# A change to a kernel

A Trainium2 kernel in raw Bass. Each change is traced through the code before it is run; then its result is given, and at the end why.

## The inputs

From the reference program:

~~~python
D_MODEL = 1024
BATCH = 1
SEQ = 256
DEPTH = 2
N_MIXERS = 2
N_A_LAYERS = (DEPTH + 1) // 2
N_B_LAYERS = DEPTH // 2
EPS = 1e-6
D_FF = ((8 * D_MODEL // 3 + 127) // 128) * 128
A_DK = 128
A_DV = 128
A_HEADS = D_MODEL // A_DK
A_CONV = 4
A_CHUNK = 64
B_HD = 64
B_HEADS = D_MODEL // B_HD
B_KV_HEADS = 4
B_WINDOW = 128
B_BLOCK = 128
DEPTH_2 = 1
HEAD_DIM = 64
ATTN_Q_HEADS = D_MODEL // (2 * HEAD_DIM)
ATTN_KV_HEADS = ATTN_Q_HEADS // 4
ATTN_GROUP = ATTN_Q_HEADS // ATTN_KV_HEADS
ATTN_WIDTH = ATTN_Q_HEADS * HEAD_DIM
KV_WIDTH = ATTN_KV_HEADS * HEAD_DIM
WINDOW = 128
BLOCK = 128
ROPE_THETA = 500000.0
ROT_DIM = HEAD_DIM // 4
RWKV_HEADS = D_MODEL // (2 * HEAD_DIM)
RWKV_WIDTH = RWKV_HEADS * HEAD_DIM
DECAY_RANK = 64
ICLR_RANK = 64
GATE_RANK = 128
N_BRANCH = 2
D_FF_2 = 4 * D_MODEL
PLE_DIM = 256
NORM_EPS = 1e-6
GN_EPS = 64e-5
O_Q = 0
O_K = O_Q + ATTN_WIDTH
O_V = O_K + KV_WIDTH
O_RWKV = O_V + KV_WIDTH
O_GATE = O_RWKV + RWKV_COLS
_drawn_inputs = setup_inputs
def setup_inputs(seed=0):
    out = dict(first_inputs(seed))
    for name, value in second_inputs(seed + 1).items():
        if name != "x":
            out[name + "_2"] = value
    return out
def setup_inputs(seed=0):
    import zlib
    import numpy as np
    out = dict(_drawn_inputs(seed))
    spreads = {}
    factors = {'ffn1_norm': 3.741,
     'ffn2_norm': 4.946,
     'a_out_norm': 4.998,
     'b_sinks': 8.577,
     'q_norm_2': 8.0,
     'k_norm_2': 8.0,
     'sink_2': 8.0,
     'w2_2': 4.435,
     'k_k_2': 4.038,
     'k_a_2': 3.266,
     'lnx_w_2': 3.857,
     'lnx_b_2': 8.0,
     'norm_ple_2': 26.328,
     'b_b_in': 6.519,
     'b_b_out': 6.877}
    for name, (base, spread) in spreads.items():
        noise = np.random.default_rng([zlib.crc32(name.encode()), seed]).standard_normal(out[name].shape)
        drawn = base * np.exp(spread * noise) if base else spread * noise
        out[name] = __import__('jax').numpy.asarray(drawn.astype(out[name].dtype))
    for name, factor in factors.items():
        out[name] = (out[name] * factor).astype(out[name].dtype)
    return out
~~~

## The kernel

This version passes the check below. Parts that the changes do not touch are left out, as marked.

~~~python
import numpy as np
import concourse.bass as bass
from concourse import mybir
F32 = mybir.dt.float32
F32R = mybir.dt.float32r
U32 = mybir.dt.uint32
ALU = mybir.AluOpType
ACT = mybir.ActivationFunctionType
AX = mybir.AxisListType
P = 128
T = 256
NB = T // P
D = 1024
KD = D // P
# ... lines 15 to 18 left out
EPS = 1e-6
# ... lines 20 to 34 left out
    where, cols = {}, 0
# ... lines 36 to 39 left out
CONST_AT, CONST_COLS = _places(CONST_PARTS)
# ... lines 41 to 59 left out
        for half in (0, 8):
# ... lines 61 to 83 left out
ROWS_A = {}
ROWS_B = {}
# ... lines 86 to 90 left out
        ROWS_A[name] = (at, n)
# ... lines 92 to 105 left out
PIECE_OF, FILL_OF, COUNT_OF = {}, {}, {}
# ... lines 107 to 125 left out
class Chain:
    def __init__(self, eng, sem):
        self.eng, self.sem, self.n, self.turn = eng, sem, 0, 0
    def __call__(self, ins):
        self.n += 1
        ins.then_inc(self.sem, 1)
# ... lines 132 to 149 left out
def build(nc, A, out, stop=None):
# ... lines 151 to 155 left out
    xT = fixed.take("xT", [P, KD, T])
    cst = fixed.take("cst", [P, CONST_COLS])
    msk = fixed.take("msk", [P, MASK_COLS], mybir.dt.uint8)
    cols = fixed.take("cols", [P, 2 * P])
    bcast = fixed.take("bcast", [P, 40])
    p_hi = fixed.take("p_hi", [P, 2, T], F32R)
    p_lo = fixed.take("p_lo", [P, 2, T], F32R)
    ba_raw = fixed.take("ba_raw", [P, KD, 16])
    small = fixed.take("small", [P, 64])
    scratch_at = fixed.at
    sq = fixed.take("sq", [P, KD, T])
    rstd = fixed.take("rstd", [P, T])
    full3 = fixed.take("full3", [P, 3, 2, T])
    h_at = fixed.at
    h_hi = fixed.take("h_hi", [P, KD, T], F32R)
    h_lo = fixed.take("h_lo", [P, KD, T], F32R)
# ... lines 172 to 186 left out
        a, b = CONST_AT[name]
        return cst[:, a:b]
    def mask8(name):
# ... lines 190 to 195 stand in the diff
    ident = constant("ident")
    ones = constant("ones")
    ones_head = constant("ones_head")
    eps_col = cst[:, CONST_AT["tiny"][0]:CONST_AT["tiny"][0] + 1]
    one_col = cst[:, CONST_AT["tiny"][0] + 3:CONST_AT["tiny"][0] + 4]
    D_ps = nc.alloc_psum_tensor("dense_ps", [P, 4, 512], F32)
    M_ps = nc.alloc_psum_tensor("mixer_ps", [P, 4, 512], F32)
    sems = {}
    def sem(name):
        if name not in sems:
            sems[name] = nc.alloc_semaphore(name)
        return sems[name]
# ... lines 208 to 211 left out
    lo_ready = sem("lo_ready")
    piece_used = sem("piece_used")
    half_filled = sem("half_filled")
# ... lines 215 to 220 stand in the diff
    rstd_ready = sem("rstd_ready")
    h_ready = sem("h_ready")
    h_rounded, cols_ready = sem("h_rounded"), sem("cols_ready")
# ... lines 224 to 229 left out
    gated = {"gu0": ("ffn1_w_gu", 0), "gu1": ("ffn2_w_gu", 0), "gu2": ("ffn1_w_gu", 1), "gu3": ("ffn2_w_gu", 1)}
    downs = {"down0": ("ffn1_w_down", 0), "down1": ("ffn2_w_down", 0), "down2": ("ffn1_w_down", 1),
             "down3": ("ffn2_w_down", 1)}
# ... lines 233 to 240 stand in the diff
               "ffn2": ["gu2", "down2"], "mixer_b": ["b_in", "b_out"], "ffn3": ["gu3", "down3"],
               "hybrid": ["in2", "up_attn", "up_rwkv", "out2"], "ffn4": ["ff1", "ff2"],
               "ple": ["ple", "ple_gate"]}
    jobs = [j for s in STAGES for j in jobs_of.get(s, [])]
# ... lines 245 to 258 stand in the diff
        chunk_of[j] = n_chunks
# ... lines 260 to 275 stand in the diff
        else:
            eng.wait_ge(piece_used, PIECE_OF[job] + pieces_of[job])
    HEAD_PIECES = [PIECE_OF["b_in"] + i for i in range(4)] + [PIECE_OF["in2"] + i for i in range(2)]
# ... lines 279 to 319 left out
    def banks(first, n, tensor=None):
# ... lines 321 to 325 left out
    a_graw, a_sq, a_ss, a_ln, a_rs, a_norm = (sem(f"a_{n}") for n in ("graw", "sq", "ss", "ln", "rs", "norm"))
# ... lines 327 to 346 left out
    def inverse_pe(pe, nt_of, x, xt, y, ready, batch, last, beside=lambda lv: None):
# ... lines 348 to 382 left out
    def inverse_act(act, y, batch, beside=lambda lv: None):
# ... lines 384 to 389 left out
    def inverse_dve(dve, nt_of, x, xt, batch, last, beside=lambda lv: None):
# ... lines 391 to 584 left out
        f0 = FILL_OF["a_in"]
# ... lines 586 to 588 left out
        def square(g, which):
            c = (2, 0)[which] + g
            act.wait_ge(a_silu, c + 1)
            act.activation(SQ_A[g][:, 4 * which:4 * which + 4, :], qkv[:, 4 * c:4 * c + 4, :], ACT.Square).then_inc(a_sq, 1)
# ... lines 593 to 714 left out
        f0 = FILL_OF["a_in"]
# ... lines 716 to 817 left out
        link(dve.scalar_tensor_tensor(out=gate(G_LOG), in0=gate(SOFT), scalar=-1.0, in1=over_free(small[:, 0:8], 2),
                                      op0=ALU.mult, op1=ALU.mult))
# ... lines 820 to 940 left out
    def att_masks_kept(act, masks):
        act.activation(masks["ident"][:, :], ident, ACT.Copy)
        for i, name in enumerate(masks["names"]):
            last = act.activation(masks["band"][:, i, :], constant(name), ACT.Copy)
        last.then_inc(att_mask, 1)
# ... lines 946 to 1038 left out
    def mixer_b_dve(dve, link, narrow, splits, split_act, before_norm, by_rms):
        f0 = FILL_OF["b_in"]
        def body(c, q):
            ps = D_ps[:, 2 * ((f0 + q) % 2):2 * ((f0 + q) % 2) + 2, :].rearrange("p a (k t) -> p (a k) t", t=T)
# ... lines 1043 to 1053 left out
        f0 = FILL_OF["b_out"]
        for e in range(2):
            wait_half(dve, "b_out", e)
            for k in range(4):
                ps = D_ps[:, 2 * ((f0 + e) % 2) + k // 2, T * (k % 2):T * (k % 2) + T]
# ... lines 1059 to 1066 left out
    gts = m.take("gts", [P, 16, T])
# ... lines 1068 to 1088 left out
    masks_c = {"ident": mm.take("ident_c", [P, P], F32R), "band": mm.take("band_c", [P, 2, T], F32R),
# ... lines 1090 to 1122 left out
    def y_c(i):
        return l_dec[:, 1, i, :]
    def y_sq(i):
# ... lines 1126 to 1131 stand in the diff
    mg_hi = m.take("mg_hi", [P, KD, T], F32R)
    mg_lo = m.take("mg_lo", [P, KD, T], F32R)
    rw_hi = m.take("rw_hi", [P, 4, T], F32R)
# ... lines 1135 to 1137 left out
    ple_gate = m.take("ple_gate", [P, KD, T])
# ... lines 1139 to 1145 left out
    c_sq, c_ss, c_rs, c_qk, c_rot, c_qkv, c_vturn = (sem(f"c_{n}") for n in ("sq", "ss", "rs", "qk", "rot", "qkv", "vturn"))
# ... lines 1147 to 1158 left out
    RT = 4
    def quarter_banks(n):
        return (M_ps if n % 2 == 0 else D_ps)[:, 2:4, :]
# ... lines 1162 to 1168 stand in the diff
    def hybrid_pe(pe, run_narrow, wide):
        f0 = FILL_OF["in2"]
        base_ = len(groups_b)
        scores, turned_, values = att_pe_steps(pe, groups_c, qk, qk, v_tok_c, buf_c, base_, masks_c, places_c(), 1)
# ... lines 1173 to 1178 left out
        def rates(part, d, to):
            p_ = slice(64 * part, 64 * part + 64)
            for i in range(4):
# ... lines 1182 to 1189 stand in the diff
            if (c, kt) == (3, 5):
                pe.wait_ge(c_qk, 1)
                five(constant("rotate"), qk).then_inc(c_rot, 1)
# ... lines 1193 to 1195 left out
            if 0 <= n < 4 and kt == 1:
                if n == 0:
                    pe.wait_ge(c_qkv, 1)
                    pe.wait_ge(att_mask, masks_c["at"])
# ... lines 1200 to 1213 left out
            if (c, kt) == (8, 6):
                pe.wait_ge(dense_drained, 2 + f0 + 8)
# ... lines 1216 to 1218 left out
        pe.wait_ge(dense_drained, 2 + f0 + COUNT_OF["in2"])
# ... lines 1220 to 1376 left out
        mean(RT - 1)
        wide("up_attn", ao_hi_c, ao_lo_c, None, lambda k: variance(RT - 1) if k == 0 else None)
# ... lines 1379 to 1385 stand in the diff
        for c, (a, b) in enumerate(Z_ROWS):
            pool.wait_ge(dense_drained, 2 + FILL_OF["in2"] + 2 + c)
            pool.tensor_tensor(zs[:, a:b, :], zp[:, a:b, 0:T], zp[:, a:b, 2:T + 2], ALU.add).then_inc(c_sum, 1)
# ... lines 1389 to 1395 left out
        pool.wait_ge(r_free, 1)
        pool.tensor_copy(x_r[:, :, :], over_mid(ident, 8))
# ... lines 1398 to 1404 stand in the diff
            a, b = Z_ROWS[part]
            act.wait_ge(c_sum, part + 1)
# ... lines 1407 to 1411 left out
        def rates(order, which, d, tensor, bank):
            act.wait_ge(c_lora, order)
            for i in range(4):
                last = act.activation((l_dec, a_lr)[which][:, d, i, :],
                                      tensor[:, bank + i // 2, T * (i % 2):T * (i % 2) + T], ACT.Sigmoid,
                                      bias=column(("w0_2", "a0_2")[which], 4 * d + i))
            last.then_inc(c_lsig, 1)
        def gates_(c):
# ... lines 1420 to 1426 stand in the diff
        splits(1)
        act.wait_ge(c_ss, 1)
        for i, (a, b) in enumerate([(0, 2), (2, 4), (4, 5)]):
            last = act.activation(sq[:, a:b, :].rearrange("p k t -> p (k t)"), M_ps[:, i, 0:T * (b - a)], ACT.Ln,
                                  bias=eps_col, scale=1.0 / 64)
        link(last)
        act.activation(sq[:, 0:5, :], sq[:, 0:5, :], ACT.Exp, scale=-0.5).then_inc(c_rs, 1)
# ... lines 1434 to 1465 left out
        act.activation(small_r[:, 32:40], small_r[:, 32:40], ACT.Exp, scale=DECAY_RATE).then_inc(r_dec, 1)
        def of_tile(name, i):
            at_ = (ROWS_A[name][0] if name in ROWS_A else P + ROWS_B[name][0]) + i
            return cols[:, at_:at_ + 1]
        def key_square(i):
            if i:
                act.wait_ge(r_ops, i)
            act.activation(kk_rs[:, :], z_row(1, i), ACT.Square, scale=of_tile("k_k_2", i)).then_inc(r_sqk, 1)
            act.activation(kd1[:, :, :], a_lr[:, :, i, :], ACT.Identity, scale=of_tile("k_a_2", i),
                           bias=small_r[:, 40 + i:41 + i]).then_inc(r_kd, 1)
        def key_root(i):
            act.wait_ge(r_ssm, i + 1)
            link(act.activation(kk_rs[:, :], kk_rs[:, :], ACT.Ln, scale=2.0 ** 24))
            act.activation(kk_rs[:, :], kk_rs[:, :], ACT.Exp, scale=-0.5,
                           bias=cst[:, CONST_AT["tiny"][0] + 2:CONST_AT["tiny"][0] + 3]).then_inc(r_rk, 1)
# ... lines 1481 to 1497 left out
        def y_root(i):
            act.wait_ge(r_var, i + 1)
            link(act.activation(y_sq(i), M_ps[:, 3, 0:T], ACT.Ln, scale=1.0 / 64,
                                bias=cst[:, CONST_AT["tiny"][0] + 1:CONST_AT["tiny"][0] + 2]))
            act.activation(y_sq(i), y_sq(i), ACT.Exp, scale=-0.5).then_inc(r_rv, 1)
        def inverse(i):
            more = i + 1 < RT
            def beside(lv):
# ... lines 1506 to 1533 left out
        act.wait_ge(dense_drained, 2 + FILL_OF["in2"] + COUNT_OF["in2"])
# ... lines 1535 to 1543 left out
    def hybrid_dve(dve, link, narrow, splits, split_act, by_rms):
        f0 = FILL_OF["in2"]
        def keep(c, q):
            ps = D_ps[:, 2 * ((f0 + q) % 2):2 * ((f0 + q) % 2) + 2, :].rearrange("p a (k t) -> p (a k) t", t=T)
            if c == 0:
                dve.tensor_tensor(qk[:, 0:4, :], ps, by_rms(4), ALU.mult).then_inc(dense_drained, 1)
            elif c == 1:
                dve.tensor_tensor(qk[:, 4, :], ps[:, 0, :], rstd[:, :], ALU.mult)
                dve.tensor_tensor(v_c[:, 0, :], ps[:, 1, :], rstd[:, :], ALU.mult)
                dve.tensor_tensor(zp[:, 0:2, 1:T + 1], ps[:, 2:4, :], by_rms(2), ALU.mult).then_inc(dense_drained, 1)
            else:
                dve.tensor_tensor(zp[:, 4 * c - 6:4 * c - 2, 1:T + 1], ps, by_rms(4),
                                  ALU.mult).then_inc(dense_drained, 1)
# ... lines 1557 to 1559 left out
        def drained(c):
# ... lines 1561 to 1564 left out
            ps = D_ps[:, 2 * ((f0 + c) % 2):2 * ((f0 + c) % 2) + 2, :].rearrange("p a (k t) -> p (a k) t", t=T)
            dve.tensor_tensor(gts[:, 4 * c - 20:4 * c - 16, :], ps, by_rms(4), ALU.mult).then_inc(dense_drained, 1)
# ... lines 1567 to 1572 left out
            if part == 3:
                last.then_inc(c_shift, 1)
        mu = ROWS_A["shift_mu_2"][0]
# ... lines 1576 to 1585 stand in the diff
        dve.scalar_tensor_tensor(out=qk[:, 0:4, :], in0=qk[:, 0:4, :], scalar=column("q_norm_2"), in1=sq[:, 0:4, :],
                                 op0=ALU.mult, op1=ALU.mult)
        dve.scalar_tensor_tensor(out=qk[:, 4, :], in0=qk[:, 4, :], scalar=column("k_norm_2"), in1=sq[:, 4, :],
# ... lines 1589 to 1619 left out
        both = small_r[:, 16:32].rearrange("p (c b) -> p c b", b=2)
        dve.tensor_tensor(small_r[:, 32:40], both[:, :, 0], both[:, :, 1], ALU.add)
        k_a = ROWS_A["k_a_2"][0]
        dve.tensor_scalar(small_r[:, 40:44], cols[:, k_a:k_a + 4], -1.0, 1.0, ALU.mult, ALU.add).then_inc(r_free, 1)
        def of_tile(name, i):
            at_ = (ROWS_A[name][0] if name in ROWS_A else P + ROWS_B[name][0]) + i
# ... lines 1626 to 1632 left out
        def scans(i):
            if i:
                dve.wait_ge(r_ex, i)
            for d in range(2):
                for b in range(NB):
                    at_ = 16 + 2 * (4 * d + i) + b
# ... lines 1639 to 1781 left out
        def product_of(job, e):
            acc = M_ps if job == "up_rwkv" else D_ps
            pair = 2 * ((FILL_OF[job] + e) % 2)
            return acc[:, pair:pair + 2, :].rearrange("p a (k t) -> p (a k) t", t=T)
        split_act(zs[:, 0:2, :], rw_hi[:, 0:2, :], rw_lo[:, 0:2, :]).then_inc(r_split, 1)
        split_act(zs[:, 2:4, :], rw_hi[:, 2:4, :], rw_lo[:, 2:4, :]).then_inc(r_split, 1)
        splits(1)
        dve.wait_ge(r_split, 2)
        for e in range(2):
            wait_half(dve, "up_attn", e)
            k4 = slice(4 * e, 4 * e + 4)
            dve.tensor_tensor(merged[:, k4, :], product_of("up_attn", e), gts[:, k4, :], ALU.mult).then_inc(dense_drained, 1)
        splits(2)
        dve.wait_ge(dense_drained, 2 + FILL_OF["up_attn"] + 2)
        for e in range(2):
            wait_half(dve, "up_rwkv", e)
            for k in (4 * e, 4 * e + 2):
                k2 = slice(k, k + 2)
                ins = dve.tensor_tensor(branch[:, k2, :], product_of("up_rwkv", e)[:, k % 4:k % 4 + 2, :],
                                        gts[:, 8 + k:10 + k, :], ALU.mult)
                if k % 4:
                    ins.then_inc(dense_drained, 1)
                    dve.wait_ge(dense_drained, 2 + FILL_OF["up_rwkv"] + e + 1)
# ... lines 1805 to 1807 left out
                split_act(merged[:, k2, :], mg_hi[:, k2, :], mg_lo[:, k2, :]).then_inc(m_ready, 1)
# ... lines 1809 to 1811 left out
    def ple_act(act, link, splits):
        splits(5)
        f0 = FILL_OF["ple_gate"]
        for e in range(2):
            wait_half(act, "ple_gate", e)
            ps = D_ps[:, 2 * ((f0 + e) % 2):2 * ((f0 + e) % 2) + 2, :].rearrange("p a (k t) -> p (a k) t", t=T)
# ... lines 1818 to 1829 stand in the diff
            link(dve.tensor_tensor(ple_gate[:, k4, :], ple_gate[:, k4, :], ple_out[:, k4, :], ALU.mult))
            dve.tensor_tensor(xT[:, k4, :], xT[:, k4, :], ple_gate[:, k4, :], ALU.add).then_inc(x_final, 1)
    with nc.Block() as block:
        @block.sync
        def _(sp):
# ... lines 1835 to 1850 left out
            def load_gated(job):
# ... lines 1852 to 1858 left out
                first = 1 if p0 == 0 else 0
# ... lines 1860 to 1900 left out
            def load_rows(names_, loaded=in_loaded):
# ... lines 1902 to 1905 left out
                count = 0
                for name in names_:
                    which, at, n = rows_of(name)
# ... lines 1909 to 1919 left out
                    if name in ("q_norm_2", "k_norm_2"):
                        for s in range(2):
                            sp.dma_start(rows[at:at + 1, which, 64 * s:64 * s + 64], A[name]).then_inc(in_loaded, 16)
# ... lines 1923 to 1928 left out
                    sp.dma_start(rows[at:at + n, which, :], flat.rearrange("(r e) -> r e", e=P)).then_inc(loaded, 16)
# ... lines 1930 to 1959 left out
        def _(pe):
# ... lines 1961 to 1964 left out
            def narrow(job):
                p0, f0 = PIECE_OF[job], FILL_OF[job]
                h0 = h_before(stage_of[job])
                def chunk(j, turn, first=False, beside=lambda c, r: None):
                    pair = (f0 + j) % 2
                    pe.wait_ge(dense_drained, f0 + j + 1 + 2 * turn)
                    for r in range(2):
                        p = p0 + 2 * j + r
                        pe.wait_ge(lo_ready, p + 1 + 4 * turn)
                        for k in range(4):
                            kt = 4 * r + k
                            if first and kt % 2 == 0:
                                pe.wait_ge(h_ready, h0 + kt // 2 + 1)
                            for nt in range(4):
                                def part(w):
                                    return w[:, p % 2, 512 * k + P * nt:512 * k + P * nt + P]
                                o = D_ps[:, 2 * pair + nt // 2, T * (nt % 2):T * (nt % 2) + T]
                                last = three(o, part(w_hi), part(w_lo), h_hi[:, kt, :], h_lo[:, kt, :],
                                             start=kt == 0 and nt % 2 == 0, stop=kt == KD - 1 and nt % 2 == 1)
# ... lines 1984 to 1990 stand in the diff
            def run_narrow(job, beside=None, after_two=lambda: None):
                n = COUNT_OF[job]
# ... lines 1993 to 2002 left out
                    chunk(done, t)
                    chunk(done + 1, t)
# ... lines 2005 to 2015 stand in the diff
                    if ready:
                        pe.wait_ge(ready[0], ready[1] + r + 1)
                    final = r == n - 1
                    order = [(k, nt) for k in range(2) for nt in range(8)]
                    if final:
                        order = [(k, nt) for nt in range(8) for k in range(2)]
                    for k, nt in order:
                        kt = 2 * r + k
                        pair = (f0 + nt // 4) % 2
                        o = acc[:, 2 * pair + nt % 4 // 2, T * (nt % 2):T * (nt % 2) + T]
                        w0 = 1024 * k + P * nt
                        last = three(o, w_hi[:, p % 2, w0:w0 + P], w_lo[:, p % 2, w0:w0 + P],
                                     mh[:, kt, :], ml[:, kt, :],
                                     start=kt == 0 and nt % 2 == 0, stop=kt == 2 * n - 1 and nt % 2 == 1)
                        if final and k == 1 and nt == 3:
# ... lines 2031 to 2044 stand in the diff
            for k in (0, 4):
                for b in range(NB):
# ... lines 2047 to 2050 left out
            def rest_turned():
                pe.wait_ge(in_loaded, 16 * IN_DMAS - 16)
                pe.wait_ge(x_ready, 1)
# ... lines 2054 to 2059 left out
            for s in STAGES[1:-1]:
# ... lines 2061 to 2066 left out
                elif s == "mixer_a":
                    mixer_a_pe(pe, run_narrow, wide)
                elif s == "mixer_b":
                    mixer_b_pe(pe, run_narrow, wide)
# ... lines 2071 to 2078 stand in the diff
                for k in range(4 * e, 4 * e + 4):
                    for b in range(NB):
                        last = pe.transpose(M_ps[:, 2 * e + b, P * (k % 4):P * (k % 4) + P],
                                            xT[:, k, P * b:P * b + P], ident)
# ... lines 2083 to 2098 stand in the diff
                elif s == "mixer_a":
                    mixer_a_pool(pool)
                elif s == "hybrid":
                    hybrid_pool(pool)
        @block.scalar
        def _(act):
            link = Chain(act, sem("act_chain"))
# ... lines 2106 to 2120 left out
            def splits(n):
                n = min(n, n_pieces - ahead[0])
                def turn(t):
                    for q in range(4):
                        split_hi(t, q)
                repeat(act, n // 4, turn)
                ahead[0] += n // 4 * 4
                for _ in range(n % 4):
                    split_hi()
                    ahead[0] += 1
# ... lines 2131 to 2165 left out
                    ahead[0] += 2
            def norm(stage):
                n = NORM[stage]
# ... lines 2169 to 2181 stand in the diff
                        name, c0 = NORM_COL[stage]
                        if stage == "ffn0" and half:
                            act.wait_ge(dense_drained, 2)
                        for k in range(4 * half, 4 * half + 4):
# ... lines 2186 to 2204 stand in the diff
                    splits(1)
            act.preload_act_table_set(LN_EXP)
            splits(1)
            act.wait_ge(start_turned, 2)
            act.activation(xT[:, 4:8, :], D_ps[:, :, 0:T], ACT.Copy).then_inc(dense_drained, 2)
            for s in STAGES[1:-1]:
                norm(s)
                if s in ("ffn0", "ffn1", "ffn2", "ffn3", "ffn4"):
# ... lines 2213 to 2217 left out
                    def body_relu(c):
# ... lines 2219 to 2224 left out
                        last.then_inc(dense_drained, 1)
                        act.wait_ge(dense_drained, 2 + f0 + c + 1)
                        for b in range(2):
                            act.activation(act2[:, b, :, :], act2[:, b, :, :], ACT.Square).then_inc(act_ready, 1)
# ... lines 2229 to 2248 left out
        def _(dve):
            link = Chain(dve, sem("dve_chain"))
            ahead = [0]
            def split_lo(turn=0, q=0):
# ... lines 2253 to 2262 left out
                dve.tensor_tensor(w_lo[:, p % 2, :], raw[:, p % RAW_SLOTS, :], w_hi[:, p % 2, :].bitcast(F32),
                                  ALU.subtract).then_inc(lo_ready, 1)
            def splits(n):
                n = min(n, n_pieces - ahead[0])
                def turn(t):
                    for q in range(4):
                        split_lo(t, q)
                repeat(dve, n // 4, turn)
                ahead[0] += n // 4 * 4
                for _ in range(n % 4):
                    split_lo()
                    ahead[0] += 1
# ... lines 2275 to 2310 left out
            def split_act(full, hi, lo):
                link(dve.tensor_copy(hi, full))
                return dve.tensor_tensor(lo, full, hi.bitcast(F32), ALU.subtract)
            def times_w(stage, halves=(0, 1)):
                name, c0 = NORM_COL[stage]
                turn_ = [st for st in STAGES if st in LATE_SCALE].index(stage)
                for j in [2 * e + i for e in halves for i in range(2)]:
                    dve.wait_ge(h_rounded, 4 * turn_ + j + 1)
                    for k in (2 * j, 2 * j + 1):
# ... lines 2320 to 2357 stand in the diff
                dve.wait_ge(dense_drained, 2 + fill_before(stage) + e + 1)
                times_w(stage, (e,))
            def next_stage(s):
                return STAGES[STAGES.index(s) + 1]
            def residual(job, scale):
                f0 = FILL_OF[job]
                for e in range(2):
                    pair = 2 * ((f0 + e) % 2)
                    wait_half(dve, job, e)
# ... lines 2367 to 2372 stand in the diff
                        before_norm(next_stage(stage_of[job]), e)
            def by_rms(n):
                return over_mid(rstd[:, :], n)
            dve.wait_ge(start_turned, 1)
            n0 = ROWS_A["ffn1_norm"][1]
            dve.tensor_copy(cols[:, 0:n0], M_ps[:, 2, T:T + n0]).then_inc(cols_ready, 1)
            dve.tensor_copy(xT[:, 0:4, :], M_ps[:, :, 0:T]).then_inc(x_ready, 1)
            dve.wait_ge(x_ready, 1)
            dve.wait_ge(cols_ready, 1)
# ... lines 2382 to 2385 left out
            def rest_kept():
                dve.wait_ge(start_turned, 3)
                dve.tensor_copy(cols[:, n0:N_ROWS_A], M_ps[:, 2, T + n0:T + N_ROWS_A])
                dve.tensor_copy(cols[:, P:P + N_ROWS_B], M_ps[:, 3, T:T + N_ROWS_B]).then_inc(cols_ready, 1)
# ... lines 2390 to 2400 stand in the diff
                    up, down = jobs_of[s]
                    f0, c0 = FILL_OF[up], chunk_of[up]
                    def body(c, q):
# ... lines 2404 to 2406 left out
                        dve.tensor_tensor(full2[:, q, :, :], upper, by_rms(2), ALU.mult).then_inc(dense_drained, 1)
                        dve.wait_ge(dense_drained, 2 + f0 + c + 1)
# ... lines 2409 to 2411 left out
                        split_act(full2[:, q, :, :], g_hi[:, k, :], g_lo[:, k, :]).then_inc(g_ready, 1)
                    def body_square(c):
                        for b in range(2):
# ... lines 2415 to 2417 left out
                            split_act(full2[:, b, :, :], g_hi[:, k, :], g_lo[:, k, :]).then_inc(g_ready, 1)
# ... lines 2419 to 2440 left out
            if STAGES[-2] != "ple":
                dve.wait_ge(dense_drained, 2 + FILL_OF[jobs[-1]] + 2)
# ... lines 2443 to 2462 left out
~~~

## The check

Each version is built for the chip and then run in the instruction-level simulator with its race detector on. The run must end, and the outputs must be finite and agree with the reference within bounds. A version can fail by a data race, a semaphore race, a deadlock, NaN or inf, wrong values, a read of memory that it has not written, or a refusal by the build. The simulator fills memory that was never written with NaN and refuses most reads of bytes that still belong to an earlier tile. The race detector takes semaphore waits and drains, with what follows from them, as order. Queue order serves between TensorE's matmuls and transposes, except in the row-tile case below; on another engine it does not order a compute instruction's write after an earlier compute instruction's read, whatever the distance. It also counts as data races, when nothing orders them, two engines on one PSUM bank and 32-partition quadrant, reads included; two matmuls from different row tiles of one tiling mode into one bank and quadrant; and two Pool instructions in which different Q7 cores both read or both write the same 16 partitions, the cores being counted from each operand's start partition. A wait on an engine's compute instruction covers its earlier compute instructions. Most reads of SBUF or PSUM bytes last written under another tensor's name are refused, padding included.

## Change 1, to the kernel above

~~~diff
--- before.py
+++ after.py
@@ -190,6 +190,8 @@
         a, b = MASK_AT[name]
         return msk[:, a:b]
     def column(name, i=0):
+        if name == "both":
+            return small[:, 48 + i:49 + i]
         if name in ROWS_A:
             return cols[:, ROWS_A[name][0] + i:ROWS_A[name][0] + i + 1]
         return cols[:, P + ROWS_B[name][0] + i:P + ROWS_B[name][0] + i + 1]
@@ -215,6 +217,8 @@
     dense_drained = sem("dense_drained")
     sq_ready = sem("sq_ready")
     sq_folded = sem("sq_folded")
+    sq_half = sem("sq_half")
+    norm_mixed = sem("norm_mixed")
     sq_summed = sem("sq_summed")
     gate_scaled = sem("gate_scaled")
     ss_ready = sem("ss_ready")
@@ -233,8 +237,8 @@
     others = {"a_in": "a_w_in", "a_out": "a_w_out", "b_in": "b_w_in", "b_out": "b_w_out", "in2": "w_in_2",
               "up_attn": "w_up_attn_2", "up_rwkv": "w_up_rwkv_2", "out2": "w_out_2", "ff1": "w_ff1_2",
               "ff2": "w_ff2_2", "ple": "w_ple_2", "ple_gate": "w_ple_gate_2"}
-    STAGES = ["start", "ffn0", "mixer_a", "ffn1", "ffn2", "mixer_b", "ffn3", "final_norm", "hybrid",
-              "ffn4", "ple", "finish"]
+    STAGES = ["start", "ffn0", "mixer_a", "ffn1", "ffn2", "mixer_b", "ffn3", "hybrid", "ffn4",
+              "ple", "finish"]
     if stop:
         STAGES = STAGES[:STAGES.index(stop) + 1] + ["finish"]
     jobs_of = {"ffn0": ["gu0", "down0"], "mixer_a": ["a_in", "a_out"], "ffn1": ["gu1", "down1"],
@@ -245,14 +249,14 @@
     kind_of = {n: k for n, k, _ in JOBS}
     pieces_of = {n: 2 * c if k == "narrow" else c for n, k, c in JOBS}
     n_pieces = PIECE_OF[jobs[-1]] + pieces_of[jobs[-1]] if jobs else 0
-    NORM = {"ffn0": 0, "mixer_a": 1, "ffn1": 2, "ffn2": 3, "mixer_b": 4, "ffn3": 5, "final_norm": 6,
-            "hybrid": 7, "ffn4": 8, "ple": 9}
+    NORM = {"ffn0": 0, "mixer_a": 1, "ffn1": 2, "ffn2": 3, "mixer_b": 4, "ffn3": 5, "hybrid": 6,
+            "ffn4": 8, "ple": 9}
     NORM_COL = {"ffn0": ("ffn1_norm", 0), "mixer_a": ("mix_norm", 0), "ffn1": ("ffn2_norm", 0),
                 "ffn2": ("ffn1_norm", 8), "mixer_b": ("mix_norm", 8), "ffn3": ("ffn2_norm", 8),
-                "final_norm": ("final_norm", 0), "hybrid": ("norm_mix_2", 0), "ffn4": ("norm_ffn_2", 0),
+                "hybrid": ("both", 0), "ffn4": ("norm_ffn_2", 0),
                 "ple": ("norm_ple_2", 0)}
     BEFORE = {"mixer_a": "down0", "ffn1": "a_out", "ffn2": "down1", "mixer_b": "down2", "ffn3": "b_out",
-              "final_norm": "down3", "ffn4": "out2", "ple": "ff2"}
+              "hybrid": "down3", "ffn4": "out2", "ple": "ff2"}
     chunk_of = {}
     n_chunks = 0
     for j in ("gu0", "gu1", "gu2", "gu3", "ff1"):
@@ -260,16 +264,20 @@
         n_chunks += COUNT_OF[j]
     LATE_SCALE = [s for s in STAGES if s in ("ffn0", "ffn1", "ffn2", "mixer_b", "ffn3", "hybrid", "ffn4")]
     SPLIT_AHEAD = LATE_SCALE + ["mixer_a"]
+    FOLDED = [n for s in STAGES if s in LATE_SCALE for n in ([6, 7] if s == "hybrid" else [NORM[s]])]
+    SQ_BEFORE = {}
+    count = 0
+    for s in STAGES[1:-1]:
+        SQ_BEFORE[s] = count
+        count += 4 if s == "hybrid" else 2 if s in LATE_SCALE else 1
     stage_of = {j: s for s, js in jobs_of.items() for j in js}
     wide_jobs = [n for n, k, _ in JOBS if k == "wide"]
     x_ready = sem("x_ready")
     x_final = sem("x_final")
-    def x_ready_at(stage):
-        return 1 if stage == "ffn0" else 2
     def fill_before(stage):
         return FILL_OF[BEFORE[stage]] if stage in BEFORE else None
     def h_before(stage):
-        return 4 * (NORM[stage] - (NORM[stage] > NORM["final_norm"]))
+        return 4 * (NORM[stage] - (NORM[stage] > NORM["hybrid"]))
     def wait_half(eng, job, e):
         if e == 0:
             eng.wait_ge(half_filled, wide_jobs.index(job) + 1)
@@ -1126,6 +1134,8 @@
         return a_lr[:, 0, i, :]
     def bonus(i):
         return a_lr[:, 1, i, :]
+    sq_w = gts[:, 0:8, :]
+    rs_x, eps_x, mean_w = full3[:, 0, 0, :], full3[:, 0, 1, :], full3[:, 1, 0, :]
     m = Map(nc, arena + 16 * T * 4, end)
     merged = m.take("merged", [P, KD, T])
     branch = m.take("branch", [P, KD, T])
@@ -1162,7 +1172,7 @@
     def z_row(k, i):
         return zs[:, 4 * k + i, :]
     def load_lora(act):
-        act.wait_ge(x_ready, 2)
+        act.wait_ge(dense_drained, 2 + FILL_OF["in2"])
         act.dma_start(lora[0:64, :, :], A["w2_2"][0].rearrange("d r c -> r d c")).then_inc(lora_loaded, 16)
         act.dma_start(lora[64:128, :, :], A["a2_2"][0].rearrange("d r c -> r d c")).then_inc(lora_loaded, 16)
         act.dma_start(g2w[:, :], A["g2_2"][0]).then_inc(lora_loaded, 16)
@@ -1182,8 +1192,17 @@
                 last = pe.matmul(to[:, i // 2, T * (i % 2):T * (i % 2) + T], lora[p_, d, P * i:P * i + P],
                                  zs[p_, 12, :], start=True, stop=True)
             last.then_inc(c_lora, 1)
+        def norms():
+            first = 2 * FOLDED.index(6)
+            for which, src in enumerate((sq, sq_w)):
+                pe.wait_ge(sq_summed, first + 2 * which + 2)
+                o = M_ps[:, which, 0:T]
+                pe.matmul(o, ones, src[:, 0, :], start=True, stop=False)
+                pe.matmul(o, ones, src[:, 4, :], start=False, stop=True).then_inc(ss_ready, 1)
         def beside_input(c, kt):
             n = c - 4
+            if (c, kt) == (1, 1):
+                norms()
             if (c, kt) == (2, 6):
                 pe.wait_ge(c_sq, 1)
                 five(ones_head, sq).then_inc(c_ss, 1)
@@ -1379,7 +1398,7 @@
         wide("up_rwkv", rw_hi, rw_lo, (r_split, 0))
         wide("out2", mg_hi, mg_lo, (m_ready, 0))
     def hybrid_pool(pool):
-        pool.wait_ge(x_ready, 2)
+        pool.wait_ge(dense_drained, 2 + FILL_OF["in2"])
         pool.memset(zp[:, :, 0:1], 0.0)
         pool.memset(zp[:, :, T + 1:T + 2], 0.0).then_inc(c_edge, 1)
         pool.wait_ge(c_edge, 1)
@@ -1398,7 +1417,6 @@
         pool.tensor_copy(xt_r[:, :, :], over_mid(ident, 8)).then_inc(r_init, 1)
     def hybrid_act(act, link, narrow, splits):
         load_lora(act)
-        att_masks_kept(act, masks_c)
         f0, p0 = FILL_OF["in2"], PIECE_OF["in2"]
         weights, turned_kept = att_act_steps(act, groups_c, small_c, buf_c, len(groups_b), places_c())
         def rows_scaled(part):
@@ -1420,7 +1438,15 @@
             act.wait_ge(dense_drained, 2 + f0 + 5 + c + 1)
             g4 = gts[:, 4 * c:4 * c + 4, :]
             act.activation(g4, g4, ACT.Sigmoid)
-        splits(2)
+        splits(1)
+        act.wait_ge(ss_ready, NORM["hybrid"] + 1)
+        link(act.activation(rs_x[:, :], M_ps[:, 0, 0:T], ACT.Ln, bias=eps_col, scale=1.0 / D))
+        act.activation(rs_x[:, :], rs_x[:, :], ACT.Exp, scale=-0.5).then_inc(rstd_ready, 1)
+        act.wait_ge(norm_mixed, 1)
+        link(act.activation(rstd[:, :], mean_w[:, :], ACT.Ln))
+        act.activation(rstd[:, :], rstd[:, :], ACT.Exp, scale=-0.5).then_inc(rstd_ready, 1)
+        att_masks_kept(act, masks_c)
+        splits(1)
         splits(2)
         act.wait_ge(dense_drained, 2 + f0 + 2)
         act.activation(sq[:, 0:5, :], qk[:, :, :], ACT.Square).then_inc(c_sq, 1)
@@ -1576,10 +1602,19 @@
         dve.tensor_scalar(small[:, 16:16 + ZT], cols[:, mu:mu + ZT], 0.5, None, ALU.mult)
         dve.tensor_scalar(small[:, 32:32 + ZT], cols[:, mu:mu + ZT], -1.0, 1.0, ALU.mult, ALU.add).then_inc(c_mu, 1)
         splits(1)
+        dve.wait_ge(rstd_ready, NORM["hybrid"] + 1)
+        dve.wait_ge(ss_ready, NORM["hybrid"] + 2)
+        link(dve.tensor_scalar(eps_x, M_ps[:, 0, 0:T], EPS / D, EPS * EPS, ALU.mult, ALU.add))
+        dve.scalar_tensor_tensor(out=mean_w, in0=M_ps[:, 1, 0:T], scalar=1.0 / D, in1=eps_x, op0=ALU.mult,
+                                 op1=ALU.add).then_inc(norm_mixed, 1)
+        dve.wait_ge(rstd_ready, NORM["hybrid"] + 2)
         drained(0)
         splits(1)
         splits(1)
         drained(1)
+        for k in range(KD):
+            dve.scalar_tensor_tensor(out=xT[:, k, :], in0=xT[:, k, :], scalar=column("final_norm", k), in1=rs_x,
+                                     op0=ALU.mult, op1=ALU.mult)
         splits(1)
         splits(1)
         dve.wait_ge(c_rs, 1)
@@ -1818,12 +1853,14 @@
             act.activation(ple_gate[:, 4 * e:4 * e + 4, :], ps, ACT.Sigmoid).then_inc(p_gate, 1)
     def ple_dve(dve, link, splits, norm):
         f0 = FILL_OF["ple"]
+        norm("ple")
+        splits(2)
         for e in range(2):
             wait_half(dve, "ple", e)
-            ps = D_ps[:, 2 * ((f0 + e) % 2):2 * ((f0 + e) % 2) + 2, :].rearrange("p a (k t) -> p (a k) t", t=T)
+            ps = M_ps[:, 2 * ((f0 + e) % 2):2 * ((f0 + e) % 2) + 2, :].rearrange("p a (k t) -> p (a k) t", t=T)
             dve.tensor_copy(ple_out[:, 4 * e:4 * e + 4, :], ps).then_inc(dense_drained, 1)
-        norm("ple")
-        splits(4)
+        splits(2)
+        dve.wait_ge(dense_drained, 2 + f0 + 2)
         for e in range(2):
             dve.wait_ge(p_gate, e + 1)
             k4 = slice(4 * e, 4 * e + 4)
@@ -1984,7 +2021,7 @@
                             if k < 3:
                                 beside(j, kt)
                         last.then_inc(piece_used, 1)
-                        if first and r and stage_of[job] in LATE_SCALE:
+                        if first and r and stage_of[job] in LATE_SCALE and job != "in2":
                             norm(stage_of[job])
                         beside(j, 4 * r + 3)
                 return chunk
@@ -2005,11 +2042,11 @@
                 repeat(pe, (n - done) // 2, turn)
                 for c in range(done + (n - done) // 2 * 2, n):
                     chunk(c, 0)
-            def wide(job, mh, ml, ready=None, beside=lambda k: None):
+            def wide(job, mh, ml, ready=None, beside=lambda k: None, midway=lambda: None):
                 p0, f0, n = PIECE_OF[job], FILL_OF[job], COUNT_OF[job]
-                acc = M_ps if job == "up_rwkv" else D_ps
-                if job != "up_rwkv":
-                    pe.wait_ge(dense_drained, f0 if job == "out2" else f0 + 2)
+                acc = M_ps if job in ("up_rwkv", "ple") else D_ps
+                if job not in ("up_rwkv", "ple"):
+                    pe.wait_ge(dense_drained, f0 if job in ("out2", "ple_gate") else f0 + 2)
                 for r in range(n):
                     p = p0 + r
                     pe.wait_ge(lo_ready, p + 1)
@@ -2031,14 +2068,27 @@
                             last.then_inc(half_filled, 1)
                         if not final and k == 0 and nt == 7:
                             beside(kt)
+                        if final and k == 1 and nt == 3:
+                            midway()
                     last.then_inc(piece_used, 1)
                     beside(2 * r + 1)
             def norm(stage):
                 if stage == "ffn0":
                     pe.wait_ge(const_loaded, 16)
-                pe.wait_ge(sq_summed, 2 * NORM[stage] + 2)
-                pe.matmul(M_ps[:, 0, 0:T], ones, sq[:, 0, :], start=True, stop=False)
-                pe.matmul(M_ps[:, 0, 0:T], ones, sq[:, 4, :], start=False, stop=True).then_inc(ss_ready, 1)
+                if stage in LATE_SCALE:
+                    pe.wait_ge(sq_summed, 2 * FOLDED.index(NORM[stage]) + 2)
+                    pe.matmul(M_ps[:, 0, 0:T], ones, sq[:, 0, :], start=True, stop=False)
+                    pe.matmul(M_ps[:, 0, 0:T], ones, sq[:, 4, :], start=False, stop=True).then_inc(ss_ready, 1)
+                    return
+                o = (D_ps if stage == "ple" else M_ps)[:, 0, 0:T]
+                for half in range(2):
+                    if half == 0:
+                        pe.wait_ge(sq_ready, SQ_BEFORE[stage] + 1)
+                    else:
+                        pe.wait_ge(sq_half, 1 + (stage == "ple"))
+                    for k in range(4 * half, 4 * half + 4):
+                        last = pe.matmul(o, ones, sq[:, k, :], start=k == 0, stop=k == KD - 1)
+                last.then_inc(ss_ready, 1)
             pe.wait_ge(x_loaded, 16 * (NB + 2))
             n0 = ROWS_A["ffn1_norm"][1]
             pe.transpose(M_ps[:, 2, T:T + n0], rows[0:n0, 0, :], ident[0:n0, 0:n0])
@@ -2071,8 +2121,7 @@
                 elif s == "hybrid":
                     hybrid_pe(pe, run_narrow, wide)
                 elif s == "ple":
-                    wide("ple", p_hi, p_lo)
-                    norm(s)
+                    wide("ple", p_hi, p_lo, midway=lambda: norm(s))
                     wide("ple_gate", h_hi, h_lo, (h_ready, h_before("ple")))
             for e in range(2):
                 pe.wait_ge(x_final, e + 1)
@@ -2083,16 +2132,21 @@
                 last.then_inc(out_turned, 1)
         @block.gpsimd
         def _(pool):
+            def folded(s, src, n, before):
+                at_ = 2 * FOLDED.index(n)
+                for half in range(2):
+                    pool.wait_ge(sq_ready, before + half + 1)
+                    k = 4 * half
+                    pool.tensor_tensor(src[:, k:k + 2, :], src[:, k:k + 2, :], src[:, k + 2:k + 4, :],
+                                       ALU.add).then_inc(sq_folded, 1)
+                    pool.wait_ge(sq_folded, at_ + half + 1)
+                    pool.tensor_tensor(src[:, k, :], src[:, k, :], src[:, k + 1, :], ALU.add).then_inc(sq_summed, 1)
             pool.wait_ge(const_loaded, 16)
             for s in STAGES[1:-1]:
-                n = NORM[s]
-                for half in range(2):
-                    pool.wait_ge(sq_ready, 2 * n + half + 1)
-                    k = 4 * half
-                    pool.tensor_tensor(sq[:, k:k + 2, :], sq[:, k:k + 2, :], sq[:, k + 2:k + 4, :],
-                                       ALU.add).then_inc(sq_folded, 1)
-                    pool.wait_ge(sq_folded, 2 * n + half + 1)
-                    pool.tensor_tensor(sq[:, k, :], sq[:, k, :], sq[:, k + 1, :], ALU.add).then_inc(sq_summed, 1)
+                if s in LATE_SCALE:
+                    folded(s, sq, NORM[s], SQ_BEFORE[s])
+                if s == "hybrid":
+                    folded(s, sq_w, 7, SQ_BEFORE[s] + 2)
                 if s == "ffn0":
                     pool.wait_ge(mask_loaded, 16)
                     pool.tensor_copy(msk[:, :], mask_f32[:, :]).then_inc(mask_kept, 1)
@@ -2169,13 +2223,13 @@
                 fill = fill_before(stage)
                 late = stage in LATE_SCALE
                 if stage in ("ffn0", "mixer_a"):
-                    act.wait_ge(cols_ready, 1 + (stage == "mixer_a"))
+                    act.wait_ge(cols_ready, 1 + 2 * (stage == "mixer_a"))
                 def square(half):
                     act.activation(sq[:, 4 * half:4 * half + 4, :], xT[:, 4 * half:4 * half + 4, :],
                                    ACT.Square).then_inc(sq_ready, 1)
                 for half in range(2):
                     if fill is None:
-                        act.wait_ge(x_ready, x_ready_at(stage))
+                        act.wait_ge(x_ready, 1)
                     else:
                         act.wait_ge(dense_drained, 2 + fill + half + 1)
                     if late:
@@ -2186,19 +2240,27 @@
                             ins = act.activation(h_hi[:, k, :], xT[:, k, :], ACT.Copy, scale=column(name, c0 + k))
                             if k % 2:
                                 ins.then_inc(h_rounded, 1)
-                    else:
-                        square(half)
+                    elif half == 0:
+                        square(0)
                     if half == 0 and stage in BEFORE or stage == "ffn0" and half == 0:
                         splits(1)
                 if late:
                     square(0)
                     square(1)
                     splits(1)
+                if stage == "hybrid":
+                    for k in range(KD):
+                        ins = act.activation(sq_w[:, k, :], xT[:, k, :], ACT.Square, scale=column("final_norm", k))
+                        if k % 4 == 3:
+                            ins.then_inc(sq_ready, 1)
                 act.preload_act_table_set(LN_EXP)
+                if stage == "hybrid":
+                    return
                 if stage == "ffn0":
                     act.wait_ge(const_loaded, 16)
                 act.wait_ge(ss_ready, n + 1)
-                link(act.activation(rstd[:, :], M_ps[:, 0, 0:T], ACT.Ln, bias=eps_col, scale=1.0 / D))
+                link(act.activation(rstd[:, :], (D_ps if stage == "ple" else M_ps)[:, 0, 0:T], ACT.Ln, bias=eps_col,
+                                    scale=1.0 / D))
                 act.activation(rstd[:, :], rstd[:, :], ACT.Exp,
                                scale=-1.0 if stage == "ffn4" else -0.5).then_inc(rstd_ready, 1)
                 if stage == "mixer_a":
@@ -2320,38 +2382,24 @@
                         last = dve.scalar_tensor_tensor(out=h_lo[:, k, :], in0=xT[:, k, :], scalar=column(name, c0 + k),
                                                         in1=h_hi[:, k, :].bitcast(F32), op0=ALU.mult, op1=ALU.subtract)
                     last.then_inc(h_ready, 1)
-            def norm(stage, to_h=True):
+            def norm(stage):
                 n = NORM[stage]
                 name, c0 = NORM_COL[stage]
                 if stage in LATE_SCALE:
                     splits(1)
+                if stage == "hybrid":
+                    return
                 dve.wait_ge(rstd_ready, n + 1)
                 if stage in LATE_SCALE:
                     return
-                if not to_h:
-                    for k in range(KD):
-                        last = dve.scalar_tensor_tensor(out=xT[:, k, :], in0=xT[:, k, :], scalar=column(name, c0 + k),
-                                                        in1=rstd[:, :], op0=ALU.mult, op1=ALU.mult)
-                    last.then_inc(x_ready, 1)
-                    dve.wait_ge(x_ready, x_ready_at("hybrid"))
-                    return
-                for j in range(6):
-                    last = None
-                    if j >= 2:
-                        i = j - 2
-                        dve.tensor_tensor(h_lo[:, 2 * i:2 * i + 2, :], full3[:, i % 3, :, :],
-                                          h_hi[:, 2 * i:2 * i + 2, :].bitcast(F32),
-                                          ALU.subtract).then_inc(h_ready, 1)
-                    if j < 4:
-                        for k in (2 * j, 2 * j + 1):
-                            last = dve.scalar_tensor_tensor(out=full3[:, j % 3, k % 2, :], in0=xT[:, k, :],
-                                                            scalar=column(name, c0 + k), in1=rstd[:, :],
-                                                            op0=ALU.mult, op1=ALU.mult)
-                    if 1 <= j < 5:
-                        i = j - 1
-                        last = dve.tensor_copy(h_hi[:, 2 * i:2 * i + 2, :], full3[:, i % 3, :, :])
-                    if last is not None:
-                        link(last)
+                for i in range(4):
+                    for k in (2 * i, 2 * i + 1):
+                        last = dve.scalar_tensor_tensor(out=full3[:, i % 3, k % 2, :], in0=xT[:, k, :],
+                                                        scalar=column(name, c0 + k), in1=rstd[:, :],
+                                                        op0=ALU.mult, op1=ALU.mult)
+                    link(last)
+                    k2 = slice(2 * i, 2 * i + 2)
+                    split_act(full3[:, i % 3, :, :], h_hi[:, k2, :], h_lo[:, k2, :]).then_inc(h_ready, 1)
                 if stage == "mixer_a":
                     splits(1)
             def before_norm(stage, e):
@@ -2367,6 +2415,9 @@
                     x2 = xT[:, 4 * e:4 * e + 4, :].rearrange("p k t -> p (k t)")
                     dve.scalar_tensor_tensor(out=x2, in0=D_ps[:, pair:pair + 2, :].rearrange("p a n -> p (a n)"),
                                              scalar=scale, in1=x2, op0=ALU.mult, op1=ALU.add).then_inc(dense_drained, 1)
+                    if e and next_stage(stage_of[job]) in ("mixer_a", "ple"):
+                        dve.wait_ge(dense_drained, 2 + f0 + 2)
+                        dve.tensor_tensor(sq[:, 4:8, :], xT[:, 4:8, :], xT[:, 4:8, :], ALU.mult).then_inc(sq_half, 1)
                     if e:
                         splits(1)
                     if next_stage(stage_of[job]) in LATE_SCALE:
@@ -2390,11 +2441,13 @@
                 link(dve.tensor_copy(full3[:, 0, :, :], M_ps[:, 1, :].rearrange("p (k t) -> p k t", t=T)))
                 link(split_act(full3[:, 0, :, :], p_hi[:, :, :], p_lo[:, :, :]))
                 dve.wait_ge(cols_ready, 2)
+                w1, w2 = ROWS_A["final_norm"][0], ROWS_A["norm_mix_2"][0]
+                dve.tensor_tensor(small[:, 48:48 + KD], cols[:, w1:w1 + KD], cols[:, w2:w2 + KD],
+                                  ALU.mult).then_inc(cols_ready, 1)
+                dve.wait_ge(cols_ready, 3)
             for s in STAGES[1:-1]:
-                if s == "hybrid":
-                    times_w(s)
                 if s != "ple":
-                    norm(s, s != "final_norm")
+                    norm(s)
                 if s == "mixer_a":
                     dve.wait_ge(mask_kept, 1)
                 if s in ("ffn0", "ffn1", "ffn2", "ffn3", "ffn4"):
~~~

### Trace

1. Hunks in order.
 - `column("both")` reads `small[:, 48:56]`.
 - New semaphores: `sq_half`, `norm_mixed`.
 - Stage `final_norm` goes; `NORM` hybrid becomes 6 and its second statistic takes slot 7; `BEFORE["hybrid"]="down3"`.
 - `FOLDED` and `SQ_BEFORE` are new count tables; `h_before` is re-keyed.
 - `sq_w = gts[:, 0:8, :]`; `rs_x`, `eps_x`, `mean_w` lie in `full3`.
 - `load_lora` and `hybrid_pool` wait `dense_drained` instead of `x_ready` 2.
 - PE `norms()` runs at (1, 1) into `M_ps` banks 0 and 1.
 - `att_masks_kept` moves later; ACT forms `rs_x` and `rstd`; DVE forms `mean_w` and rescales `xT`.
 - `ple` accumulates in `M_ps`; its norm goes to `D_ps` bank 0, midway through the job.
 - mixer_a and ple sum eight squares on PE, half of them from DVE.
 - Pool gets `folded`; the DVE norm loop is rewritten; `cols_ready` gains a third step.

2. Algebra. With s = sum x², A = s/D + eps and m = mean((x·w1)²), the second norm needs w1·w2·x·A^-0.5/(m/A + eps)^0.5 = w1·w2·x/(m + eps·A)^0.5. The code has `EPS / D, EPS * EPS` on bank 0, adds bank 1 over D, then Ln and Exp at -0.5. The formula is exact, and `rs_x` gives the residual xT·w1·rs.

3. `small[:, 48:56]`. DVE writes it after `cols_ready` 2, increments to 3 and waits 3 itself; ACT waits `1 + 2 * (stage == "mixer_a")` = 3 before any hybrid read. Hybrid writes `small` at 16 and 32, each `ZT` wide; `zs[p_, 12, :]` suggests 13 tiles, ending at 45. Other writers of `small` lie in left-out lines, so only the printed ranges can be cleared.

4. Square counts. `SQ_BEFORE`: ffn0 0, mixer_a 2, ffn1 3, ffn2 5, mixer_b 7, ffn3 9, hybrid 11, ffn4 15, ple 17. ACT gives one for mixer_a and ple, four for hybrid, two elsewhere. PE at mixer_a waits `sq_ready` 3, at ple 18. `sq_half` is raised on `e` = 1 of down0 and of ff2, giving 1 and 2. These agree.

5. Folded counts. `FOLDED` = [0, 2, 3, 4, 5, 6, 7, 8]. Index of 6 is 5, so PE waits `sq_summed` 12 and 14; Pool waits `sq_folded` 11, 12, then 13, 14. ffn4 has index 7 and waits 16. `ss_ready`: ffn3 6, hybrid 7 and 8, ffn4 9, ple 10. `rstd_ready` follows the same numbers. `h_before("hybrid")` stays 24, ffn4 28, ple 32. Closed.

6. Can `norms()` at (1, 1) starve? PE there needs in2's third piece, index p0+2. ACT splits one in the first half of its norm, one after the squares, one in `splits(1)` before waiting `ss_ready` 7: three. The old pair of norms also gave two before hybrid_act. DVE splits one in `residual` at e = 1, one in `norm`, one before `rstd_ready`: three. Piece p0+2 reuses p0's slot, which chunk 0 has released by then. The fourth is split at the latest by the later `splits(1)`. No cycle appears.

7. PSUM in hybrid. ACT reads bank 0 while PE may write bank 1: distinct banks. DVE reads bank 0 only after `rstd_ready` 7, which ACT's Exp raises after its Ln, and bank 1 after `ss_ready` 8. PE's next printed `M_ps` write, `five(ones_head, sq)`, waits `c_sq`, which ACT raises after `norm_mixed`. No collision.

8. `rs_x` and `sq_w`. `gts` begins at the arena, since `merged` starts at `arena + 16 * T * 4`; ACT writes it after `dense_drained` shows down3 drained, hence PE finished with ffn3's operands. DVE overwrites `gts` only from chunk 5, after PE has read it in chunk 1. `full3` holds `rs_x` until the rescale; other hybrid tiles mapped over that scratch are in left-out lines, so the overlap cannot be tested further.

9. The `xT` rescale is a DVE write after DVE's own reads in `times_w`, which queue order does not cover. `times_w` raises `h_ready`; PE waits it in chunk 0, then raises `ss_ready`, which DVE waits as 8. ACT's reads for `sq` and `sq_w` precede its `rstd_ready` increment. Both are ordered. The rescale carries no increment, but `residual("out2")` follows later linked DVE work that covers it.

10. `times_w("hybrid")` now runs from `before_norm` through `residual("down3")`, because hybrid is the next stage and is in `LATE_SCALE`; the explicit call is gone, so `h_ready` gets four, not eight. Its `h_rounded` turn still counts by `LATE_SCALE`.

11. The old wait on `x_ready` 2. `load_lora` and Pool now wait 2 + FILL of in2, that is, down3 drained. Printed lines keep no wait on `x_ready` above 1.

12. mixer_a `sq[:, 4:8]`. DVE's new write follows ffn0's Pool and PE use, since DVE waited `rstd_ready` 1 behind `ss_ready` and `sq_summed`. Its input `xT[:, 4:8]` is covered by `dense_drained` 2 + f0 + 2. ffn1's ACT square comes after `ss_ready` 2. Closed.

13. The norm loop. i = 3 reuses `full3[:, 0]`, read by the subtraction of i = 0. `link(last)` at i = 1 is issued after that subtraction, and waiting on it covers the earlier reads. The copy into `h_hi` is linked before the subtraction.

14. ple norm in `D_ps` bank 0: might DVE still be reading ff2's output there? PE's first matmul waits only `sq_ready` 18, which covers ff2's half 0. Half 0 lies in pair `f0 % 2`. Fills before ff2: four gated jobs of 11 = 44, a_in 8, b_in 3 (1536 columns), in2 9 (4480), ff1 8, totalling 72, and every wide job adds 2. FILL is even, so half 0 is pair 0, banks 0 and 1. The first matmul is safe, and half 1 is in banks 2 and 3. The counting itself is left out; the sizes come from the input constants.

15. ple in `M_ps` waits no drain. Its last reader is ffn4's Ln on ACT, and PE passed later ACT drains. The finish transposes wait `x_final`, after the DVE copies. `ple_gate` waits `dense_drained` f0, equal to 2 + FILL(ple), the total after ff2; and its `h_ready` wait follows ACT's read of `D_ps` bank 0.

16. Deadlock in ple? K = 256 gives one piece; PE needs it split. ACT and DVE both split it before their waits on `ss_ready` and `rstd_ready`. With `splits(2)`, the drain and `splits(2)` again DVE reaches all four gate pieces. PE's gate needs `h_ready`, raised before the first pair. `dve.wait_ge(dense_drained, 2 + f0 + 2)` orders the `ple_out` read. No cycle.

17. Weighing. No printed line yields a failure. The riskiest new access is the ple sum in `D_ps` bank 0, closed by the even fill and ACT's `dense_drained` wait before `square(0)`. What remains is unseen aliasing over `full3` and `small`. The forecast is a pass.

Verdict before the run: it passes the check (chance of passing: 80 in 100).

### Result

The version passed the check. It also gave the right result on a Trainium2 chip.

## Why change 1 passed

A near version failed with a data race:

~~~text
PsumBankConflict: PSUM bank conflict (core 0): Activation READ(mixer_ps) and the earlier PE WRITE(mixer_ps) both use PSUM bank 4, partitions 0-31, and nothing orders them: the earlier instruction is PE instruction #8853 and engine Activation is only synchronized with PE instructions through #8851.
Prior Instruction I-8320 :  PE Matmult out=[dt.float32@mixer_ps_set+256:[[2048, 128], [1, 256]]] in=[dt.float32@gts_114_set+1024:[[4096, 128], [1, 256]], dt.float32@cst_53_set+128:[[2180, 128], [1, 128]]] start_tensor_calc=False stop_tensor_calc=True tile_size=(128, 128) tile_position=(0, 0)  update:S[ss_ready]++1
[cut]
~~~

From that version to this one:

~~~diff
--- before.py
+++ after.py
@@ -1197,5 +1197,5 @@
             for which, src in enumerate((sq, sq_w)):
                 pe.wait_ge(sq_summed, first + 2 * which + 2)
-                o = M_ps[:, 0, T * which:T * which + T]
+                o = M_ps[:, which, 0:T]
                 pe.matmul(o, ones, src[:, 0, :], start=True, stop=False)
                 pe.matmul(o, ones, src[:, 4, :], start=False, stop=True).then_inc(ss_ready, 1)
@@ -1606,5 +1606,5 @@
         dve.wait_ge(ss_ready, NORM["hybrid"] + 2)
         link(dve.tensor_scalar(eps_x, M_ps[:, 0, 0:T], EPS / D, EPS * EPS, ALU.mult, ALU.add))
-        dve.scalar_tensor_tensor(out=mean_w, in0=M_ps[:, 0, T:2 * T], scalar=1.0 / D, in1=eps_x, op0=ALU.mult,
+        dve.scalar_tensor_tensor(out=mean_w, in0=M_ps[:, 1, 0:T], scalar=1.0 / D, in1=eps_x, op0=ALU.mult,
                                  op1=ALU.add).then_inc(norm_mixed, 1)
         dve.wait_ge(rstd_ready, NORM["hybrid"] + 2)
~~~

The place most easily broken is the pair of statistics sums. PE's `norms()` closes the first sum with `ss_ready` 7 and may go on to the second while ACT, having waited only for `NORM["hybrid"] + 1` = 7, runs the `Ln` on `M_ps[:, 0, 0:T]`. Nothing orders that read with the second sum, so the two must use different banks. `o = M_ps[:, which, 0:T]` puts the sums in banks 0 and 1 of `M_ps`, and DVE reads the second from `M_ps[:, 1, 0:T]`.

The near version had `M_ps[:, 0, T * which:T * which + T]`, disjoint columns of one bank. Its message shows this: a write at `mixer_ps_set+256` from `gts_114_set`, which holds `sq_w`, updating `ss_ready`. Activation was synchronized only through #8851, likely the first sum's closing matmul; #8853 is likely the printed write, and the `Ln` the read, which the message does not name.

The rule, in the check and the Trainium skill's PSUM page, is that two engines on one bank and 32-partition quadrant conflict even at different columns.

DVE's read of bank 0 is safe in either form: it follows `rstd_ready` 7, raised after the `Ln`, and `ss_ready` 8, raised by the last matmul. The near version on a chip: not run.

The trace in hindsight. Step 7 decided it: "ACT reads bank 0 while PE may write bank 1: distinct banks" is the separation whose loss the near version's message reports. Step 17 ranked the `ple` sum in `D_ps` bank 0 as riskiest; no run shows that spot failing.

At least two numbers in the trace are false, though neither changes a conclusion. Step 3 reads 13 tiles, ending at 45: the gates begin at chunk 5, and at chunk 4 `zp[:, 4 * c - 6:4 * c - 2, 1:T + 1]` fills tiles 10 to 13, so there are 14 tiles and the range ends at 46, still below 48. Step 14's 4480 columns for `in2` are 4608, nine whole chunks of 512; its count of 9 is right. The other recounts agree: `SQ_BEFORE` 11, 15 and 17, `sq_summed` 12, 14 and 16, `h_ready` bases 24, 28 and 32, and 72 fills before the wide ones.

Step 3 left other writers of `small` open and step 8 left aliasing over `full3` open; the simulator pass settles both for the simulator. The start of `gts` in step 8, the split counts of step 6 and the fill counts of step 14 rested on left-out lines or a guess.

To carry over. When a second PE accumulation is issued right after a first whose result another engine reads on its own semaphore count, check that the two sums lie in different PSUM banks, not merely in different columns.
